# A change to a kernel

A Trainium2 kernel in Tile. Each change is traced through the code before it is run; then its result is given, and at the end why.

## The inputs

From the reference program:

~~~python
D_MODEL = 1024
BATCH = 1
SEQ = 2048
DEPTH = 1
D_MIX = D_MODEL
HEAD_DIM = 64
ATTN_WIDTH = D_MIX // 2
ATTN_HEADS = ATTN_WIDTH // HEAD_DIM
CONV_DIM = D_MIX - ATTN_WIDTH
CONV_GROUPS = 8
CONV_K = 3
D_FF = 2816
BLOCK_Q = 128
EPS = 1e-6
N_MOD = 6
IN_SPLITS = (ATTN_WIDTH, 2 * ATTN_WIDTH, 3 * ATTN_WIDTH, 3 * ATTN_WIDTH + ATTN_HEADS,
             3 * ATTN_WIDTH + ATTN_HEADS + CONV_DIM, 3 * ATTN_WIDTH + ATTN_HEADS + 2 * CONV_DIM)
D_IN = 3 * ATTN_WIDTH + ATTN_HEADS + 3 * CONV_DIM
kernel_name = "hymba_fox_shortconv_convffn_adaln"
_drawn_inputs = setup_inputs
def setup_inputs(seed: int = 0) -> dict:
    key = jax.random.key(seed)
    ks = jax.random.split(key, 16)
    f32 = jnp.float32
    nrm = lambda k, shape, std: jax.random.normal(k, shape, f32) * std
    return {
        "x": nrm(ks[0], (BATCH, SEQ, D_MODEL), 1.0),
        "c": nrm(ks[1], (BATCH, D_MODEL), 1.0),
        "w_ada": nrm(ks[2], (DEPTH, D_MODEL, N_MOD * D_MODEL), 0.5 * D_MODEL ** -0.5),
        "b_ada": nrm(ks[3], (DEPTH, N_MOD * D_MODEL), 0.02),
        "norm1_g": 1.0 + nrm(ks[4], (DEPTH, D_MODEL), 0.02),
        "w_in": nrm(ks[5], (DEPTH, D_MODEL, D_IN), D_MODEL ** -0.5),
        "b_forget": jax.random.uniform(ks[6], (DEPTH, ATTN_HEADS), f32, 1.0, 4.0),
        "q_norm_g": 1.0 + nrm(ks[7], (DEPTH, HEAD_DIM), 0.02),
        "k_norm_g": 1.0 + nrm(ks[8], (DEPTH, HEAD_DIM), 0.02),
        "conv_mix_w": nrm(ks[9], (DEPTH, CONV_K, CONV_DIM), CONV_K ** -0.5),
        "w_out": nrm(ks[10], (DEPTH, D_MIX, D_MODEL), D_MIX ** -0.5),
        "norm2_g": 1.0 + nrm(ks[11], (DEPTH, D_MODEL), 0.02),
        "w_up": nrm(ks[12], (DEPTH, D_MODEL, 2 * D_FF), D_MODEL ** -0.5),
        "ffn_conv_w": nrm(ks[13], (DEPTH, CONV_K, 2 * D_FF), CONV_K ** -0.5),
        "w_down": nrm(ks[14], (DEPTH, D_FF, D_MODEL), D_FF ** -0.5),
    }
def setup_inputs(seed=0):
    import zlib
    import numpy as np
    out = dict(_drawn_inputs(seed))
    spreads = {}
    factors = {'norm1_g': 6.038,
     'q_norm_g': 200.0,
     'k_norm_g': 200.0,
     'norm2_g': 63.172,
     'b_forget': 57.136}
    for name, (base, spread) in spreads.items():
        noise = np.random.default_rng([zlib.crc32(name.encode()), seed]).standard_normal(out[name].shape)
        drawn = base * np.exp(spread * noise) if base else spread * noise
        out[name] = __import__('jax').numpy.asarray(drawn.astype(out[name].dtype))
    for name, factor in factors.items():
        out[name] = (out[name] * factor).astype(out[name].dtype)
    return out
~~~

## The kernel

This version passes the check below. Parts that the changes do not touch are left out, as marked.

~~~python
from contextlib import ExitStack
from itertools import chain
import concourse.bass as bass
import concourse.tile as tile
from concourse import mybir
from concourse.masks import make_identity
from concourse._compat import with_exitstack
F32 = mybir.dt.float32
F32R = mybir.dt.float32r
F16 = mybir.dt.float16
BF16 = mybir.dt.bfloat16
I32 = mybir.dt.int32
AF = mybir.ActivationFunctionType
ALU = mybir.AluOpType
AX = mybir.AxisListType
PSUM = bass.MemoryType.PSUM
DRAM = bass.MemoryType.DRAM
P = 128
S = 2048
D = 1024
H = 8
DH = 64
AW = 512
CD = 512
DFF = 2816
NT = S // P
KD = D // P
# ... lines 28 to 32 left out
WU = (NT + 1) * P
WB = 9
# ... lines 35 to 38 left out
LINES = 528
NTEMP = 7
@with_exitstack
def kernel_body(
# ... lines 43 to 46 left out
    w_ada: bass.AP,
    b_ada: bass.AP,
    norm1_g: bass.AP,
    w_in: bass.AP,
    b_forget: bass.AP,
# ... lines 52 to 60 left out
):
    nc = tc.nc
    V, A, G, T = nc.vector, nc.scalar, nc.gpsimd, nc.tensor
    x, c, out = x[0], c[0:1], out[0]
    w_ada, b_ada, w_in, w_out, w_up, w_down = w_ada[0], b_ada[0:1], w_in[0], w_out[0], w_up[0], w_down[0]
    b_forget, ffn_conv_w, conv_mix_w = b_forget[0:1], ffn_conv_w[0], conv_mix_w[0]
    const = ctx.enter_context(tc.tile_pool(name="const", bufs=1))
    edge = ctx.enter_context(tc.tile_pool(name="edge", bufs=1, side="right"))
    edge.tile([P, 120], F32, name="edge")
    dram = ctx.enter_context(tc.tile_pool(name="dram", bufs=1, space=DRAM))
# ... lines 71 to 74 left out
    v_sc = dram.tile([S, AW], F32, name="v_sc")
    v16_sc = dram.tile([4, S, 2, P], F16, name="v16_sc")
    nf_sc = dram.tile([H, S], F32, name="nf_sc")
    m_at = [dram.tile([P, S], F32, name=f"m_at{i}") for i in range(4)]
    m_cv = [dram.tile([P, S], F32, name=f"m_cv{i}") for i in range(4)]
    x1_sc = [dram.tile([P, D], F32, name=f"x1_sc{i}") for i in range(NT)]
    y_op = {n: [dram.tile([P, D], F32, name=f"y_{n}_{j}") for j in range(NJ)] for n in ("b11", "b21", "b22", "t1", "t2", "t3", "t4")}
    w_sc = [dram.tile([P, 2 * D], F32, name=f"w_sc{j}") for j in range(NJ)]
    up_sc = [dram.tile([P, 7 * D], F16, name=f"up_sc{i}") for i in range(NPAIR)]
# ... lines 84 to 87 left out
    ones = const.tile([P, P], F32, name="ones")
    V.memset(ones, 1.0)
    maskb = const.tile([P, P], BF16, name="maskb")
    V.memset(maskb, 0.0)
    G.affine_select(out=maskb, in_=maskb, pattern=[[-1, P]], compare_op=ALU.is_ge, fill=NEG, base=0, channel_multiplier=1)
    cst = const.tile([P, P], F32, name="cst")
    g2n = const.tile([P, KD], F32, name="g2n")
    fcw = const.tile([P, 132], F32, name="fcw")
    a1 = const.tile([P, KD], F32, name="a1")
    sh1 = const.tile([P, KD], F32, name="sh1")
    a2 = const.tile([P, KD], F32, name="a2")
    sh2 = const.tile([P, KD], F32, name="sh2")
    cact = const.tile([P, KD], F32, name="cact")
# ... lines 101 to 103 left out
    gates = const.tile([P, 2 * D], F32, name="gates")
    halo = const.tile([P, 2 * NPAIR, 2], F32, name="halo")
    G.memset(halo, 0.0)
    bf_b = const.tile([P, H], F32, name="bf_b")
    fg = const.tile([P, H, NT], F32, name="fg")
    vmax = const.tile([P, NT], F32, name="vmax")
# ... lines 110 to 115 left out
        yield V.tensor_scalar(b, v.bitcast(I32), 1, None, op0=ALU.logical_shift_right)
# ... lines 117 to 122 left out
    def rsqrt(*args):
        for _ in rsqrt_steps(*args):
            pass
    def pool_copy(dst, src):
        G.tensor_scalar(dst, src, 1.0, 0.0, op0=ALU.mult, op1=ALU.add)
    K = tc.keep_in_program_order
    def mm3(acc, ah, al, bh, bl, first, last, pin=True):
        for a, b, st, sp in ((ah, bh, first, False), (ah, bl, False, False), (al, bh, False, last)):
            ins = T.matmul(acc, lhsT=a, rhs=b, start=st, stop=sp)
            if pin:
                K(ins)
    st = ExitStack()
    end = ctx.enter_context(ExitStack())
    with ExitStack() as ph:
        wpool = ph.enter_context(tc.tile_pool(name="wpool", bufs=8))
        ps_t = ph.enter_context(tc.tile_pool(name="ps_t", bufs=2, space=PSUM))
        ps_m = ph.enter_context(tc.tile_pool(name="ps_m", bufs=6, space=PSUM))
        h_hi = [[None] * 4 for _ in range(KD)]
        h_lo = [[None] * 4 for _ in range(KD)]
        def alloc_h(pool, chunks):
            for k in range(KD):
                for i in chunks:
                    t = pool.tile([P, 1024], F16, name=f"h{k}_{i}")
                    h_hi[k][i], h_lo[k][i] = t[:, 0:512], t[:, 512:1024]
        scales = wpool.tile([P, 8], F32, name="scales", bufs=1)
        rh = scales[:, 0:1]
        def power_of_two(pool, m, s, top):
            n = m.shape[1]
            pt = pool.tile([P, 512], F32, tag="tr", name="pt")
            K(T.transpose(pt[0:n, 0:P], m, ident))
            top = top[0:n, 0:n]
            K(V.tensor_reduce(top[:, 0:1], pt[0:n, 0:P], axis=AX.X, op=ALU.max))
            K(V.tensor_scalar(top, ident[0:n, 0:n], top[:, 0:1], None, op0=ALU.mult))
            yield
            pt = pool.tile([P, 512], F32, tag="tr", name="pt")
            K(T.matmul(pt[:, 0:n], lhsT=ones[0:n, :], rhs=top, start=True, stop=True))
# ... lines 159 to 163 left out
        def unscale(rw, both, inv):
            V.tensor_tensor(both, rw, rh, op=ALU.mult)
            V.reciprocal(inv, both)
        junk_w = wpool.tile([P, LINES], BF16, name="junk_w", bufs=1)
        def weigh(raw, n, at):
            A.activation(junk_w[:, 0:n], raw, AF.Abs, accum_out=at)
        def scaled_split(pair, raw, scale):
            hi, lo = pair
            A.activation(hi, raw, AF.Copy, scale=scale)
            V.scalar_tensor_tensor(lo, raw, scale, hi, op0=ALU.mult, op1=ALU.subtract)
        def weight_group(srcs, shape, tag, at_once=1):
            n = len(srcs)
            g = wpool.tile([P, 16], F32, tag="group", name="group", bufs=3)
            rw, both, inv, eps, m, top = g[:, 0:1], g[:, 1:2], g[:, 2:3], g[:, 3:4], g[:, 4:5], g[:, 5:6]
            sums = g[:, 8 : 8 + n]
            raws, pairs = [], []
            def steps():
                for src in srcs:
                    raws.append(wpool.tile([P, LINES], F32, tag="wr", name="wr")[:, 0:512])
                    nc.sync.dma_start(raws[-1].rearrange("p (k n) -> p k n", n=shape[-1]) if len(shape) == 3 else raws[-1], src)
                yield
                for i, raw in enumerate(raws):
                    weigh(raw, 512, sums[:, i : i + 1])
                    if i % 2:
                        yield
                V.tensor_reduce(m, sums, axis=AX.X, op=ALU.max)
                chain = power_of_two(ps_t, m, rw, top)
                next(chain)
                yield
                yield
                next(chain, None)
                unscale(rw, both, inv)
                V.scalar_tensor_tensor(eps, both, EPS, both, op0=ALU.mult, op1=ALU.mult)
                yield
                for n, raw in enumerate(raws, 1):
                    t = wpool.tile([P, 2 * LINES], F16, tag=tag, name=tag)
                    pair = t[:, 0:512], t[:, 512:1024]
                    scaled_split(pair, raw, rw)
                    pairs.append([p.rearrange("p (k n) -> p k n", n=shape[-1]) if len(shape) == 3 else p for p in pair])
# ... lines 203 to 206 left out
            return pairs, (inv, eps), steps()
        def columns_of(col, tag):
            return weight_group([w_in[k * P : (k + 1) * P, col : col + AW] for k in range(KD)], [P, AW], tag)
        def conv_group(j):
            return weight_group(
                [
                    w_in[hf * 512 : (hf + 1) * 512, col + j * P : col + (j + 1) * P].rearrange("(k p) n -> p k n", p=P)
                    for col in (3 * AW + H, 3 * AW + H + 2 * CD, 3 * AW + H + CD) for hf in range(2)
                ],
                [P, 4, P], ("wh", "wl")[j % 2], 2 if j else 1,
            )
        with ExitStack() as pa:
            ap = pa.enter_context(tc.tile_pool(name="ap", bufs=1, side="right"))
            wap = tc.tile_pool(name="wap", bufs=4)
            wap_pool = wap.__enter__()
            sm = ap.tile([P, P], F32, name="sm")
            sm2 = ap.tile([P, P], F32, name="sm2")
            sm3 = ap.tile([P, P], F32, name="sm3")
            V.memset(sm, 0.0)
            V.memset(sm3, 0.0)
            rows = lambda v: v.rearrange("a (r k) -> (a r) k", k=P)
            nc.sync.dma_start(sm[64:72, :], rows(c))
            nc.sync.dma_start(sm[0:48, :], rows(b_ada))
            nc.sync.dma_start(sm[48:56, :], rows(norm1_g))
            x_t = []
            hap = tc.tile_pool(name="ha", bufs=1, side="right")
            ha = hap.__enter__()
            hf0 = [ha.tile([P, 512], F32, name=f"hf{k}") for k in range(KD)]
            h0 = [[ha.tile([P, 512], F32R, name=f"h{e}{k}") for e in "hl"] for k in range(KD)]
            wsum = ap.tile([P, KD], F32, name="wsum")
            wv16 = []
            def load_x(ch):
                for i in range(4 * ch, 4 * ch + 4):
                    x_t.append(ap.tile([P, D], F32, tag="x", name="x_t", bufs=8))
                    nc.sync.dma_start(x_t[i], x[i * P : (i + 1) * P, :])
            load_x(0)
            pt = ps_t.tile([P, 512], F32, tag="tr", name="pt")
            T.transpose(pt[:, 0:P], sm, ident)
            V.tensor_copy(cst[:, 0:72], pt[:, 0:72])
            cc = cst[:, 64:72]
            ce = ap.tile([P, KD], F32, name="ce")
            A.activation(ce, cc, AF.Exp, scale=-1.0)
            V.tensor_scalar(ce, ce, 1.0, None, op0=ALU.add)
            V.reciprocal(ce, ce)
            V.tensor_tensor(cact, cc, ce, op=ALU.mult)
# ... lines 252 to 315 stand in the diff
                    pool_copy(h_hi[k][ch], hf32)
                    K(V.tensor_tensor(h_lo[k][ch], hf32, h_hi[k][ch], op=ALU.subtract))
                    return
                K(A.activation(h0[k][0], hf32, AF.Copy))
                return lambda: K(V.tensor_tensor(h0[k][1], hf32, h0[k][0].bitcast(F32), op=ALU.subtract))
            def value_products(pv, ch, t, k):
                ah, al = [h[:, t * P : (t + 1) * P] for h in ((h_hi[k][ch], h_lo[k][ch]) if ch else h0[k])]
                for n in range(2):
                    bh, bl = [w[:, n * 260 : (n + 1) * 260] for w in (wv16 if ch else wv)[k]]
                    mm3(pv[n][:, 0:260], ah, al, bh, bl, k == 0, k == KD - 1)
            hs = scales[:, 2:4]
            hm = scales[:, 4:6]
            htop = scales[:, 6:8]
            def first_scales():
                t, u = [ap.tile([P, KD], F32, tag=n, name="abs") for n in ("abs_a", "abs_s")]
                for src, dst in ((a1, t), (sh1, u)):
                    K(V.tensor_scalar(dst, src, -1.0, None, op0=ALU.mult))
                    K(V.tensor_tensor(dst, dst, src, op=ALU.max))
                K(V.scalar_tensor_tensor(t, t, 32.0, u, op0=ALU.mult, op1=ALU.add))
                K(V.tensor_reduce(hm[:, 0:1], t, axis=AX.X, op=ALU.max))
                K(V.tensor_reduce(hm[:, 1:2], wsum, axis=AX.X, op=ALU.max))
                yield
                chain = power_of_two(ps_t, hm, hs, htop)
                next(chain)
                yield
                next(chain, None)
                K(V.tensor_copy(rh, hs[:, 0:1]))
                K(V.tensor_scalar(a1, a1, rh, None, op0=ALU.mult))
                K(V.tensor_scalar(sh1, sh1, rh, None, op0=ALU.mult))
                yield
                for k in range(KD):
                    t = ap.tile([P, 2 * LINES], F16, tag="wv", name="wv16", bufs=8)
                    pair = t[:, 0 : AW + H], t[:, LINES : LINES + AW + H]
                    scaled_split(pair, rv[k], hs[:, 1:2])
                    wv16.append(pair)
                    if k == 3:
                        yield
                unscale(hs[:, 1:2], hm[:, 0:1], hm[:, 1:2])
                yield
            def pin(norms):
                for ins in norms:
# ... lines 357 to 387 stand in the diff
            for i, g in enumerate((q_norm_g, k_norm_g)):
                for j in range(2):
                    nc.sync.dma_start(sm3[84 + i : 85 + i, j * DH : (j + 1) * DH], g)
            fr = rows(ffn_conv_w)
            nc.sync.dma_start(sm2, fr[0:P, :])
            nc.sync.dma_start(sm3[86:90, :], fr[P:132, :])
            for ch in range(4):
                if ch == 2:
                    load_x(3)
                    for g, col in ((0, 2 * D), (1, 5 * D)):
                        nc.sync.dma_start(gates[:, g * D : (g + 1) * D], b_ada[0, col : col + D].partition_broadcast(P))
                for t in range(4):
                    i = ch * 4 + t
                    if (ch, t) == (2, 1):
                        pin(normalize(3))
                    if i < 3:
                        pv = early[i]
                    else:
                        pv = [ps_m.tile([P, 512], F32, tag="mm", name="pv") for _ in range(2)]
                        for k in range(KD):
# ... lines 408 to 427 stand in the diff
                    if i == 5:
                        hap.__exit__(None, None, None)
                        alloc_h(ph.enter_context(tc.tile_pool(name="hc", bufs=1)), (2, 3))
                    if i == 4:
                        w_k, u_k, group = columns_of(AW, "wh")
                    if i >= 4:
                        next(group)
                    if i >= 12:
                        next(group)
            pt = ps_t.tile([P, 512], F32, tag="tr", name="pt")
            T.transpose(pt[:, 0:P], sm3, ident)
            T.transpose(pt[:, P : 2 * P], sm2, ident)
            V.tensor_copy(cst[:, 72:90], pt[:, 72:90])
            V.tensor_copy(g2n, pt[:, 56:64])
            V.tensor_copy(fcw[:, 0:P], pt[:, P : 2 * P])
            V.tensor_copy(fcw[:, P:132], pt[:, 86:90])
            V.tensor_scalar(gq[:, 0:1], cst[:, 84:85], 0.125, None, op0=ALU.mult)
            V.tensor_copy(gq[:, 1:2], cst[:, 85:86])
        bp = ph.enter_context(tc.tile_pool(name="bp", bufs=2))
        loads = tc.tile_pool(name="lp", bufs=1, side="right")
        lp = loads.__enter__()
        n = [P, P]
        f2 = fg.rearrange("p h t -> p (h t)")
        e_ = bp.tile(n, F32, tag="e_", name="e_", bufs=1)
        s_ = bp.tile(n, F32, tag="s_", name="s_", bufs=1)
        p_ = bp.tile(n, F32, tag="p_", name="p_", bufs=1)
        V.tensor_scalar(e_, f2, -1.0, None, op0=ALU.mult)
        V.tensor_tensor(e_, e_, f2, op=ALU.max)
        A.activation(e_, e_, AF.Exp, scale=-1.0)
        V.tensor_scalar(s_, e_, 2.0, None, op0=ALU.add)
        V.reciprocal(s_, s_)
        V.tensor_tensor(s_, s_, e_, op=ALU.mult)
        V.tensor_tensor(e_, s_, s_, op=ALU.mult)
        V.tensor_scalar(p_, e_, 1.0 / 17, None, op0=ALU.mult)
        for m in range(7, 0, -1):
            V.scalar_tensor_tensor(p_, p_, 1.0 / (2 * m + 1), e_, op0=ALU.add, op1=ALU.mult)
        V.scalar_tensor_tensor(p_, p_, 1.0, s_, op0=ALU.add, op1=ALU.mult)
        V.tensor_scalar(e_, f2, 0.0, None, op0=ALU.min)
        V.scalar_tensor_tensor(f2, p_, -2.0, e_, op0=ALU.mult, op1=ALU.add)
        tri = bp.tile(n, F32, tag="p_", name="tri", bufs=1)
        G.affine_select(out=tri, in_=ones, pattern=[[1, P]], compare_op=ALU.is_ge, fill=0.0, base=0, channel_multiplier=-1)
        blk = bp.tile([P, H, NT], F32, tag="s_", name="blk", bufs=1)
        G.affine_select(
            out=blk, in_=ones.rearrange("p (h t) -> p h t", h=H), pattern=[[-NT, H], [0, NT]],
            compare_op=ALU.is_ge, fill=0.0, base=0, channel_multiplier=1,
        )
        G.affine_select(
            out=blk, in_=blk, pattern=[[NT, H], [1, NT]], compare_op=ALU.is_gt, fill=0.0, base=0, channel_multiplier=-1,
        )
        G.affine_select(
            out=blk, in_=blk, pattern=[[NT, H], [0, NT]], compare_op=ALU.is_ge, fill=0.0, base=NT - 1,
# ... lines 479 to 481 left out
        def running_sum():
            pc = ps_t.tile([P, 512], F32, tag="tr", name="pc")
            K(T.matmul(pc[:, 0:P], lhsT=f2, rhs=tri, start=True, stop=True))
            V.tensor_copy(cum, pc[:, 0:P])
        def running_offset():
            po = ps_t.tile([P, 512], F32, tag="tr", name="po")
            K(T.matmul(po[:, 0:1], lhsT=blk.rearrange("p h t -> p (h t)"), rhs=cum[:, P - 1 : P], start=True, stop=True))
# ... lines 489 to 494 left out
        def largest_gains():
            pt = ps_t.tile([P, 512], F32, tag="tr", name="pt")
            K(T.transpose(pt[0:2, 0:P], gq, ident))
            V.tensor_reduce(gm[:, 0:1], pt[0:2, 0:P], axis=AX.X, op=ALU.max, apply_absolute_value=True)
            V.tensor_scalar(gm, ident[0:2, 0:2], gm[:, 0:1], 8.0, op0=ALU.mult, op1=ALU.mult)
        def gain_scales():
            pt = ps_t.tile([P, 512], F32, tag="tr", name="pt")
            K(T.matmul(pt[:, 0:2], lhsT=ones[0:2, :], rhs=gm, start=True, stop=True))
# ... lines 503 to 513 left out
        def largest_value():
            vm = bp.tile([P, 1], F32, name="vm", bufs=1)
            V.tensor_reduce(vm, vmax, axis=AX.X, op=ALU.max)
            pt = ps_t.tile([P, 512], F32, tag="tr", name="pt")
            K(T.transpose(pt[0:1, 0:P], vm, ident))
            V.tensor_reduce(vr, pt[0:1, 0:P], axis=AX.X, op=ALU.max)
        def value_scale():
            pt = ps_t.tile([P, 512], F32, tag="tr", name="pt")
            K(T.matmul(pt[:, 0:1], lhsT=ones[0:1, :], rhs=vr, start=True, stop=True))
# ... lines 523 to 528 left out
        def value_tile(i):
            vt = bp.tile([P, AW], F32, tag="tf", name="vt")
            nc.sync.dma_start(vt, v_sc[i * P : (i + 1) * P, :])
            def split():
                vo = bp.tile([P, H, P], F16, tag="th", name="vo")
                v3 = vt.rearrange("p (h d) -> p h d", d=DH)
                A.activation(vo[:, :, 0:DH], v3, AF.Copy, scale=vs)
                V.scalar_tensor_tensor(vo[:, :, DH:P], v3, vs, vo[:, :, 0:DH], op0=ALU.mult, op1=ALU.subtract)
# ... lines 537 to 542 left out
        def value_tiles(i):
            if splits:
                splits.pop()()
            if i < NT:
                splits.append(value_tile(i))
        def project(w, units, col, gain, dst_hi, dst_lo, hooks, lull, group):
            def finish(i, qn):
                pt = ps_t.tile([P, 512], F32, tag="tr", name="pt")
                for j in range(4):
                    K(T.transpose(
# ... lines 553 to 557 left out
                A.activation(tf, pt, AF.Copy, scale=gain)
                pool_copy(th, tf)
                V.tensor_tensor(tl, tf, th, op=ALU.subtract)
# ... lines 561 to 563 left out
            for i in range(NT):
                ch, t = divmod(i, 4)
                acc = ps_m.tile([P, 512], F32, tag="mm", name="acc")
                for k in range(KD):
                    ah, al = h_hi[k][ch][:, t * P : (t + 1) * P], h_lo[k][ch][:, t * P : (t + 1) * P]
                    mm3(acc, ah, al, w[k][0], w[k][1], k == 0, k == KD - 1)
                    if k == 3 and lull[0] <= i < lull[1]:
                        magnitudes()
                    if k == MID and len(normed) == 3:
                        finish(*normed.pop(0))
                next(group)
                a3 = acc.rearrange("p (h d) -> p h d", d=DH)
                sq = bp.tile([P, 512], F32, tag="z", name="sq")
                A.activation(sq, acc, AF.Square)
                r = bp.tile([P, 16], F32, tag="r", name="r")[:, 0:H]
                V.tensor_reduce(r, sq.rearrange("p (h d) -> p h d", d=DH), axis=AX.X, op=ALU.add)
                V.tensor_scalar(r, r, 1.0 / DH, units[1], op0=ALU.mult, op1=ALU.add)
                rsqrt(bp, r, H, "rq")
                qn = bp.tile([P, H, DH], F32, tag="qn", name="qn", bufs=4)
                V.tensor_tensor(qn, a3, r.unsqueeze(2).broadcast_to([P, H, DH]), op=ALU.mult)
                normed.append((i, qn))
# ... lines 585 to 590 left out
            def finish_last():
                finish(*normed.pop(0))
# ... lines 593 to 595 left out
        def load_ada(m):
            col, q = (3, 4, 2, 5)[m // 4] * D, m % 4
            wms = [lp.tile([P, 256], F32, tag="wm", name="wm", bufs=16) for _ in range(KD)]
            for k, wm in enumerate(wms):
                nc.sync.dma_start(wm, w_ada[k * P : (k + 1) * P, col + q * 256 : col + (q + 1) * 256])
            return col, q, wms
        def modulate(col, q, wms):
            acc = bp.tile([P, 256], F32, tag="mo", name="mo", bufs=2)
            for k, wm in enumerate(wms):
                if k == 0:
                    V.tensor_scalar(acc, wm, cact[:, 0:1], None, op0=ALU.mult)
                else:
                    V.scalar_tensor_tensor(acc, wm, cact[:, k : k + 1], acc, op0=ALU.mult, op1=ALU.add)
            def columns():
                pm = ps_t.tile([P, 512], F32, tag="tr", name="pm")
                for u in range(2):
                    K(T.matmul(
                        pm[:, u : u + 1], lhsT=acc[:, u * P : (u + 1) * P], rhs=ones[:, 0:1], start=True, stop=True
                    ))
                j = q * 2
                if col == 3 * D:
# ... lines 617 to 622 left out
            def rows():
                o = (0 if col == 2 * D else D) + q * 256
                pm = ps_t.tile([P, 512], F32, tag="tr", name="pm")
                K(T.matmul(pm[:, 0:256], lhsT=ones, rhs=acc, start=True, stop=True))
                V.tensor_tensor(gates[:, o : o + 256], pm[:, 0:256], gates[:, o : o + 256], op=ALU.add)
            return columns if col in (3 * D, 4 * D) else rows
        pieces, ahead = [], []
        def piece():
            if pieces:
                pieces.pop(0)()
            if ahead:
                pieces.append(modulate(*ahead.pop(0)))
            if taken[1] < 16:
                ahead.append(load_ada(taken[1]))
# ... lines 637 to 640 left out
        def magnitudes():
            while len(up_tiles) == 3 or seen[0] == 88 and up_tiles:
                n, t = up_tiles.pop(0)
                K(A.activation(t, t, AF.Abs, accum_out=l1[:, n : n + 1]))
            if seen[0] < 88:
# ... lines 646 to 649 left out
                up_tiles.append((n, t))
                seen[0] += 1
        def down_sums():
            todo = []
            def load(j):
                ab = [lp.tile([P, D], F32, tag="wd", name="wd", bufs=4) for _ in range(2)]
                for e, w in enumerate(ab):
                    K(nc.sync.dma_start(w, w_down[(2 * j + e) * P : (2 * j + e + 1) * P, :]))
                todo.append(ab)
            def keep(j, n, src0, src1, op):
                t = lp.tile([P, 512], F32, tag="ws", name="ws", bufs=6)
                K(V.tensor_tensor(t, src0, src1, op=op))
                kept.append(lambda: K(nc.sync.dma_start(w_sc[j][:, n * 512 : (n + 1) * 512], t)))
                return t
            ws = bp.tile([P, 2 * NJ], F32, name="wsum", bufs=1)
            junk = bp.tile([P, D], BF16, name="junk", bufs=1)
# ... lines 666 to 668 left out
            for j in range(NJ):
                if j + 1 < NJ:
                    load(j + 1)
                while kept:
                    kept.pop(0)()
                wide = todo.pop(0)
                (a11, a21), (a12, a22) = [[w[:, 0:512], w[:, 512:1024]] for w in wide]
                s1 = keep(j, 0, a21, a22, ALU.add)
                yield
                keep(j, 2, a11, a21, ALU.subtract)
                s2 = keep(j, 1, s1, a11, ALU.subtract)
                yield
                keep(j, 3, a12, s2, ALU.subtract)
                for e in range(2):
                    w = wide.pop(0)
                    K(A.activation(junk, w, AF.Abs, accum_out=ws[:, 2 * j + e : 2 * j + e + 1]))
                yield
            K(V.tensor_reduce(bf_b[:, 0:1], ws, axis=AX.X, op=ALU.max))
            while True:
                while kept:
                    kept.pop(0)()
                yield
        wsums = down_sums()
        def up_scales():
            m = bp.tile([P, 2], F32, name="m", bufs=1)
            t, u = [bp.tile([P, KD], F32, tag=n, name="abs", bufs=1) for n in ("p_", "s_")]
# ... lines 695 to 698 left out
            V.tensor_reduce(m[:, 0:1], t, axis=AX.X, op=ALU.max)
            V.tensor_reduce(m[:, 1:2], l1, axis=AX.X, op=ALU.max)
            yield
            pt = ps_t.tile([P, 512], F32, tag="tr", name="pt")
            K(T.transpose(pt[0:2, 0:P], m, ident))
            V.tensor_reduce(gm[:, 0:1], pt[0:2, 0:P], axis=AX.X, op=ALU.max)
            V.tensor_scalar(gm, ident[0:2, 0:2], gm[:, 0:1], None, op0=ALU.mult)
            yield
            pt = ps_t.tile([P, 512], F32, tag="tr", name="pt")
            K(T.matmul(pt[:, 0:2], lhsT=ones[0:2, :], rhs=gm, start=True, stop=True))
# ... lines 709 to 720 left out
        w_q, u_q, group = columns_of(0, "wl")
        last_k = project(w_k, u_k, AW, gq[:, 1:2], k_hi, k_lo, {0: largest_gains, 1: gain_scales, 3: running_sum, 4: running_offset, 7: largest_value, 9: value_scale}, (0, 13), group)
        convs = [conv_group(0)]
        last_q = project(w_q, u_q, 0, gq[:, 0:1], q_hi, q_lo, {0: last_k, 1: last_k, 2: last_k, 3: piece, 6: piece, 9: piece, 12: piece, 15: piece}, (2, 15), convs[0][2])
        def load_head(h):
            pr, r0 = h // 2, (h % 2) * DH
            r1 = r0 + DH
            tiles, steps = [], []
            load = lambda *a: steps.append(lambda: nc.sync.dma_start(*a))
            for tag, srcs in (("kh", (k_hi,)), ("qs", (q_hi, q_lo)), ("kl", (k_lo,))):
                t = sp.tile([P, S], F16, tag=tag, name=tag)
                for n, src in enumerate(srcs):
                    load(t[n * DH : (n + 1) * DH, :], src[r0:r1, pr, :])
                tiles.append(t)
            t = sp.tile([P, S], F32, tag="nf", name="nf")
            load(t, nf_sc[h].partition_broadcast(P))
            for k in (tiles[0], tiles[2]):
                steps.append(lambda k=k: K(G.tensor_scalar(k[DH:P, :], k[0:DH, :], 1.0, 0.0, op0=ALU.mult, op1=ALU.add)))
            return (*tiles, t), steps
        for j in range(4):
            w, (inv, _), _ = convs[j]
            w = {name: w[2 * n : 2 * n + 2] for n, name in enumerate("xcb")}
            if j < 3:
                convs.append(conv_group(j + 1))
            zp = None
            for ch in range(4):
                if j == 3 and ch == 2:
                    loads.__exit__(None, None, None)
                    sp = st.enter_context(tc.tile_pool(name="sp", bufs=2, side="right"))
                    head, steps = load_head(0)
                    for step in steps:
                        step()
                pr = {}
                for name in ("x", "c", "b"):
                    pr[name] = ps_m.tile([P, 512], F32, tag="mm", name="pr")
                    for k in range(KD):
                        wh, wl = w[name][k // 4]
                        mm3(pr[name], wh[:, k % 4, :], wl[:, k % 4, :], h_hi[k][ch], h_lo[k][ch], k == 0, k == KD - 1)
                        if (j, ch, k) == (0, 0, MID):
                            last_q()
                    if j < 3 or (ch, name) == (0, "x"):
                        magnitudes()
                    if j < 3:
                        next(convs[j + 1][2])
                    next(wsums)
                z = bp.tile([P, LINES], F32, tag="z", name="z")[:, 0:514]
                if ch == 0:
                    G.memset(z[:, 0:2], 0.0)
                else:
                    G.tensor_copy(z[:, 0:2], zp[:, 512:514])
                A.activation(z[:, 2:514], pr["x"], AF.Copy, scale=inv)
                V.scalar_tensor_tensor(z[:, 2:514], pr["c"], inv, z[:, 2:514], op0=ALU.mult, op1=ALU.mult)
                zp = z
                if j or ch:
                    piece()
                if (j, ch) == (3, 0):
                    scales = up_scales()
                elif j == 3:
                    next(scales)
                bt = bp.tile([P, 512], F32, tag="qn", name="bt", bufs=4)
                A.activation(bt, pr["b"], AF.Copy, scale=inv)
                y = bp.tile([P, 512], F32, tag="tf", name="y")
                cw = [cst[:, 72 + 4 * m + j : 73 + 4 * m + j] for m in range(3)]
                G.tensor_scalar(y, z[:, 0:512], cw[0], None, op0=ALU.mult)
# ... lines 785 to 787 left out
                V.tensor_reduce(vmax[:, 4 * j + ch : 4 * j + ch + 1], y, axis=AX.X, op=ALU.max, apply_absolute_value=True)
                nc.scalar.dma_start(m_cv[j][:, ch * 512 : (ch + 1) * 512], y)
# ... lines 790 to 792 left out
    def raw_tile():
        return fq.tile([P, 1024], F32, tag="raw", name="raw", bufs=4)
    def pair_tiles():
        return (
            fq.tile([P, 1024], F32R, tag="hi", name="hi", bufs=4),
            fq.tile([P, 1024], F32R, tag="lo", name="lo", bufs=4),
        )
    def halves(tiles):
        return [[t[:, n * 512 : (n + 1) * 512] for t in tiles] for n in range(2)]
    order = (4, 5, 6, 7, 0, 1, 2, 3)
    wo, kept, src, wps, mp = {}, {}, {}, {}, {}
    def load_out(n):
# ... lines 805 to 810 left out
        return (
            lambda: K(G.tensor_tensor(t, t, gates[:, n0 : n0 + 512], op=ALU.mult)),
            lambda: K(A.activation(wo["junk"][:, 0:512], t, AF.Abs, accum_out=sums[:, n : n + 1])),
        )
    def out_scales(pool):
        K(V.tensor_reduce(om[:, 0:1], vmax, axis=AX.X, op=ALU.max))
        K(V.scalar_tensor_tensor(om[:, 0:1], vi, 32768.0, om[:, 0:1], op0=ALU.mult, op1=ALU.max))
        K(V.tensor_reduce(om[:, 1:2], sums, axis=AX.X, op=ALU.max))
        yield
        gm = rim[0:2, 22:24]
        pt = pool.tile([P, 512], F32, tag="x", name="pt")
        K(T.transpose(pt[0:2, 0:P], om, ident))
        top = rim[0:2, 24:25]
        K(V.tensor_reduce(top, pt[0:2, 0:P], axis=AX.X, op=ALU.max))
        K(V.tensor_tensor(gm, ident[0:2, 0:2], top.broadcast_to([2, 2]), op=ALU.mult))
        yield
        pt = pool.tile([P, 512], F32, tag="x", name="pt")
        K(T.matmul(pt[:, 0:2], lhsT=ones[0:2, :], rhs=gm, start=True, stop=True))
# ... lines 829 to 831 left out
        K(V.tensor_scalar(b0, b1, 0x7F800000, None, op0=ALU.bitwise_and))
        K(V.reciprocal(s1, s0))
        K(V.tensor_scalar(b0, b1, 0x7F800000, None, op0=ALU.bitwise_and))
        K(V.tensor_scalar(osc, s0, 16384.0, None, op0=ALU.mult))
# ... lines 836 to 843 left out
    def scaled_pair(tile, raw, scale):
        hi, lo = tile[:, 0:512], tile[:, 512:1024]
        K(A.activation(hi, raw, AF.Copy, scale=scale))
        K(V.scalar_tensor_tensor(lo, raw, scale, hi, op0=ALU.mult, op1=ALU.subtract))
        return hi, lo
    def prepare(Q, hf, i):
        k = order[i]
        if Q == 0:
            if (hf, i // 2) not in wps:
                wps[hf, i // 2] = fq.tile([P, 2048], F16, tag=("hi", "lo")[hf], name="wp", bufs=4)
# ... lines 854 to 859 left out
    def mixed(pool):
        todo = [(Q, hf, i) for Q in range(4) for hf in range(2) for i in range(8)]
        early = pool.tile([P, 4096], F16, tag="at", name="early")
# ... lines 863 to 868 left out
        for n, (Q, hf, i) in enumerate(todo):
# ... lines 870 to 883 left out
            if i == 0:
                acc = [ps_d.tile([P, 512], F32, tag="d", name="acc") for _ in range(4)]
# ... lines 886 to 899 left out
    with ExitStack() as ph:
        cs = ph.enter_context(tc.tile_pool(name="cs", bufs=6))
        cp = ph.enter_context(tc.tile_pool(name="cp", bufs=2))
# ... lines 903 to 924 left out
        def product(g):
            if len(products) > g:
                return
            while len(products) < min(g + GROUP, len(chunks)):
                h, u, _, i, c0, cw, last = chunks[len(products)]
# ... lines 930 to 938 left out
        def scores(un):
# ... lines 940 to 945 left out
            while taken[0] < len(chunks) and chunks[taken[0]][:2] == (un["h"], un["u"]):
                _, _, p, i, c0, cw, last = chunks[taken[0]]
# ... lines 948 to 962 left out
        def weights(un):
# ... lines 964 to 970 left out
            un["wide"] = wide = cp.tile([P, 2, WU - WB * P], F16, tag="wide", name="wide", bufs=3)
        def turn(un):
# ... lines 973 to 976 left out
            wide = un["wide"]
# ... lines 978 to 989 left out
            def rest():
                tl, pt, th = late.pop(0)
                K(V.tensor_tensor(tl, pt, th, op=ALU.subtract))
# ... lines 993 to 1044 left out
                    tm = cp.tile([P, 1024], F32, tag="wide", name="tm", bufs=3)[:, 0:512]
# ... lines 1046 to 1053 left out
        for s in range(H * nu + 8):
            h, u = divmod(s, nu)
            run = []
            if h < H:
                if u == 0:
                    steps = []
# ... lines 1060 to 1081 left out
            if s == H * nu:
                st.close()
                fq = end.enter_context(tc.tile_pool(name="fq", bufs=2, side="right"))
                ps_d = end.enter_context(tc.tile_pool(name="ps_d", bufs=4, space=PSUM, side="right"))
# ... lines 1086 to 1102 left out
    with ExitStack() as ph:
        fp = ph.enter_context(tc.tile_pool(name="fp", bufs=1))
# ... lines 1105 to 1132 left out
        def operand_scales():
            rim = part["rim"]
            m, gm, top, sc, inv = rim[:, 24:26], rim[0:2, 28:30], rim[0:2, 32:33], rim[:, 36:38], rim[:, 40:41]
# ... lines 1136 to 1162 left out
        def norm2(Q):
            if Q == 0:
                part["rim"] = fp.tile([P, 96], F32, name="rim2")
            ss = fp.tile([P, 16], F32, tag="ss", name="ss", bufs=2)[:, 0:4]
# ... lines 1167 to 1179 left out
            for k in range(4):
                if Q % 2 == 0:
                    for n, name in enumerate(("b11", "b21")):
                        h = columns(Q, 4 * n + k)
                        hi, lo = pair(name, k)
# ... lines 1185 to 1225 left out
        def norm2_late(Q):
            ss = fp.tile([P, 16], F32, tag="ss", name="ss", bufs=2)[:, 0:4]
# ... lines 1228 to 1244 left out
            if Q % 2 == 0:
                for k in range(4):
                    for n, name in enumerate(("b11", "b21")):
# ... lines 1248 to 1252 left out
                        hi, lo = pair(name, k)
# ... lines 1254 to 1292 left out
            for k in range(4):
                first = turn(Q, k)
# ... lines 1295 to 1309 left out
        add = lambda o, a, b: K(V.tensor_tensor(o, a, b, op=ALU.add))
# ... lines 1311 to 1317 left out
            raws = [raw_tile() if i else fp.tile([P, 1024], F32, tag="first", name="raw", bufs=2) for _ in range(2)]
# ... lines 1319 to 1379 left out
        def split_pair(raw):
            hi, lo = pair_tiles()
# ... lines 1382 to 1385 left out
        def split_scaled(raw):
            hi, lo = [fq.tile([P, 2048], F16, tag=t, name=t, bufs=4)[:, 0:1024] for t in ("hi", "lo")]
# ... lines 1388 to 1396 left out
        def load_operands(hv, p, j):
            w, y = plan[p]
            raw = raw_tile()
# ... lines 1400 to 1429 left out
                t12 = fq.tile([P, 1024], F32, tag="lo", name="t12", bufs=4)
# ... lines 1431 to 1436 left out
            t34 = fq.tile([P, 1024], F32, tag="lo", name="t34", bufs=4)
# ... lines 1438 to 1445 left out
        def up(hv):
# ... lines 1447 to 1474 left out
                y = fq.tile([P, 1024], F32, tag="hi", name="y", bufs=4)
# ... lines 1476 to 1481 left out
            for i in range(NPAIR):
                o11, o12, os2, os4, os3, o22, os1 = ops
                flush()
                X, Y, Z = [
# ... lines 1486 to 1535 left out
        def down(hv, side):
# ... lines 1537 to 1552 left out
            inv = part["rim"][:, 40:41]
# ... lines 1554 to 1559 left out
            def rest():
                if not spare:
                    g = fp.tile([P, 1024], F32, tag="first", name="g", bufs=2)
                    spare.extend((g[:, 0:512], g[:, 512:1024]))
                return spare.pop(0)
# ... lines 1565 to 1597 left out
            for e, (p, j) in enumerate(todo):
# ... lines 1599 to 1619 left out
                if j == 0 and p in (0, 2, 3, 5):
                    acc = banks({0: "dddd", 2: "uuud", 3: "dddu", 5: "uudd"}[p])
                if j != NJ - 2:
                    for t in range(4):
                        c = slice(t * P, (t + 1) * P)
                        for jj in (j,) if j < NJ - 1 else (j - 1, j):
                            yh, yl, wh, wl = pairs[p, jj]
# ... lines 1627 to 1637 left out
        steps = {Q: (norm2 if Q < 2 else norm2_late)(Q) for Q in range(4)}
        weights = first_weights()
        early = chain(steps[0], (None for _ in range(1)), steps[1], weights)
        for n, _ in enumerate(mix, 8):
            if n >= 17 and n % 8 != 7:
                next(early, None)
        for _ in early:
# ... lines 1645 to 1650 left out
def kernel(**inputs):
# ... lines 1652 to 1658 left out
    for name in _INS:
        a = _np.ascontiguousarray(inputs[name])
        arrays[f"in_{name}_dram"] = a
        args.append(nc.dram_tensor(f"in_{name}_dram", a.shape, _mybir.dt.from_np(a.dtype), kind="ExternalInput").ap())
    for i, (shape, dtype) in enumerate(_OUTS):
        dt = _mybir.dt.from_np(_np.dtype(dtype))
        args.append(nc.dram_tensor(f"out_{i}_dram", shape, dt, kind="ExternalOutput").ap())
# ... lines 1666 to 1669 left out
~~~

## The check

Each version is built for the chip and then run in the instruction-level simulator with its race detector on. The run must end, and the outputs must be finite and agree with the reference within bounds. A version can fail by a data race, a semaphore race, a deadlock, NaN or inf, wrong values, a read of memory that it has not written, or a refusal by the build. The simulator fills memory that was never written with NaN and refuses most reads of bytes that still belong to an earlier tile. Tile gives a tile its slot at its first write; tiles of one tag take their slots in the order in which the code first writes them, while other ready work may be reordered; a deadlock over slots is found when the kernel is built. The race detector takes semaphore waits and drains, with what follows from them, as order. Queue order serves between TensorE's matmuls and transposes, except in the row-tile case below; on another engine it does not order a compute instruction's write after an earlier compute instruction's read, whatever the distance. It also counts as data races, when nothing orders them, two engines on one PSUM bank and 32-partition quadrant, reads included; two matmuls from different row tiles of one tiling mode into one bank and quadrant; and two Pool instructions in which different Q7 cores both read or both write the same 16 partitions, the cores being counted from each operand's start partition. A wait on an engine's compute instruction covers its earlier compute instructions. Most reads of SBUF or PSUM bytes last written under another tensor's name are refused, padding included.

## Change 1, to the kernel above

~~~diff
--- before.py
+++ after.py
@@ -252,64 +252,85 @@
             bg = ap.tile([P, KD], F32, name="bg")
             V.scalar_tensor_tensor(bg, cst[:, KD : 2 * KD], 1.0, cst[:, 48:56], op0=ALU.add, op1=ALU.mult)
             wv, rv = [], []
-            def modulation(j, other=()):
-                other = iter(other)
-                pmod = ps_t.tile([P, 512], F32, tag="tr", name="pmod")
-                wa = wap_pool.tile([P, KD, 2 * P], F32, tag="wa", name="wa")
-                for s in range(2):
-                    nc.sync.dma_start(
-                        wa[:, :, s * P : (s + 1) * P],
-                        w_ada[:, s * D + j * P : s * D + (j + 1) * P].rearrange("(k p) n -> p k n", p=P),
-                    )
-                raw = wpool.tile([P, LINES], F32, tag="wr", name="wvr")[:, 0 : AW + H]
-                rv.append(raw)
-                nc.sync.dma_start(raw, w_in[j * P : (j + 1) * P, 2 * AW : 3 * AW + H])
-                acc = [wap_pool.tile([P, 2 * P], F32, tag=f"mo{e}", name="acc", bufs=2) for e in range(2)]
+            groups = [(0,), (1, 2), (3, 4), (5, 6), (7,)]
+            wide = []
+            def load_group(js):
+                n = len(js) * P
+                tiles = [wap_pool.tile([P, KD * 2 * P], F32, tag="wa", name="wa").rearrange("p (k n) -> p k n", n=2 * n) for _ in js]
+                rows_of = KD // len(js)
+                for e, wa in enumerate(tiles):
+                    for s in range(2):
+                        c0 = s * D + js[0] * P
+                        nc.sync.dma_start(
+                            wa[:, :, s * n : (s + 1) * n],
+                            w_ada[e * rows_of * P : (e + 1) * rows_of * P, c0 : c0 + n].rearrange("(k p) n -> p k n", p=P),
+                        )
+                wide.append([wa[:, k, :] for wa in tiles for k in range(rows_of)])
+                for j in js:
+                    raw = wpool.tile([P, LINES], F32, tag="wr", name="wvr")[:, 0 : AW + H]
+                    rv.append(raw)
+                    nc.sync.dma_start(raw, w_in[j * P : (j + 1) * P, 2 * AW : 3 * AW + H])
+            def modulation(js, lows):
+                wa, n = wide.pop(0), len(js) * P
+                acc = [ap.tile([P, LINES], F32, tag="wv", name="acc", bufs=8)[:, 0 : 2 * n] for _ in range(2)]
                 for k in range(KD):
                     a = acc[k % 2]
                     if k < 2:
-                        K(V.tensor_scalar(a, wa[:, k, :], cact[:, k : k + 1], None, op0=ALU.mult))
+                        K(V.tensor_scalar(a, wa[k], cact[:, k : k + 1], None, op0=ALU.mult))
                     else:
-                        K(V.scalar_tensor_tensor(a, wa[:, k, :], cact[:, k : k + 1], a, op0=ALU.mult, op1=ALU.add))
-                    for _ in range(2):
-                        for ins in other:
-                            K(ins)
-                            break
-                for ins in other:
-                    K(ins)
-                for s in range(2):
-                    for e in range(2):
-                        K(T.matmul(
-                            pmod[:, s : s + 1], lhsT=acc[e][:, s * P : (s + 1) * P], rhs=ones[:, 0:1], start=e == 0, stop=e == 1
-                        ))
+                        K(V.scalar_tensor_tensor(a, wa[k], cact[:, k : k + 1], a, op0=ALU.mult, op1=ALU.add))
+                    if k in (4, 6) and lows:
+                        lows.pop(0)()
+                pmod = ps_t.tile([P, 512], F32, tag="tr", name="pmod")
+                for m, j in enumerate(js):
+                    for s in range(2):
+                        for e in range(2):
+                            c0 = s * n + m * P
+                            K(T.matmul(
+                                pmod[:, 2 * m + s : 2 * m + s + 1], lhsT=acc[e][:, c0 : c0 + P], rhs=ones[:, 0:1],
+                                start=e == 0, stop=e == 1,
+                            ))
+                return pmod
+            def modulated(j, pmod):
                 K(A.activation(sh1[:, j : j + 1], pmod[:, 0:1], AF.Identity, bias=cst[:, j : j + 1]))
                 K(A.activation(
                     a1[:, j : j + 1], pmod[:, 1:2], AF.Identity,
                     bias=bg[:, j : j + 1], scale=cst[:, 48 + j : 49 + j],
                 ))
-                hi, lo = [wpool.tile([P, LINES], F32R, tag=t, name=t)[:, 0 : AW + H] for t in ("wh", "wl")]
-                A.activation(hi, raw, AF.Copy)
-                V.tensor_tensor(lo, raw, hi.bitcast(F32), op=ALU.subtract)
-                weigh(raw, AW + H, wsum[:, j : j + 1])
-                wv.append((hi, lo))
+            def value_weights(js):
+                for j in js:
+                    raw = rv[j]
+                    hi, lo = [wpool.tile([P, LINES], F32R, tag=t, name=t)[:, 0 : AW + H] for t in ("wh", "wl")]
+                    K(A.activation(hi, raw, AF.Copy))
+                    K(V.tensor_tensor(lo, raw, hi.bitcast(F32), op=ALU.subtract))
+                    wv.append((hi, lo))
+                for j in js:
+                    K(A.activation(junk_w[:, 0 : AW + H], rv[j], AF.Abs, accum_out=wsum[:, j : j + 1]))
             def normalize(ch):
                 ss = ap.tile([P, 16], F32, tag="ss", name="ss", bufs=2)[:, 0:4]
                 for t in range(4):
                     i = ch * 4 + t
                     junk = ap.tile([P, D], BF16, tag="junk", name="junk")
                     K(A.activation(junk, x_t[i], AF.Square, accum_out=ss[:, t : t + 1]))
+                    if ch == 1 and t == 1:
+                        yield
+                if ch == 1:
+                    yield
                 yield V.tensor_scalar(ss, ss, 1.0 / D, EPS, op0=ALU.mult, op1=ALU.add)
                 yield from rsqrt_steps(ap, ss, 4, "r")
                 for t in range(4):
                     i = ch * 4 + t
                     if ch < 1 and t % 2:
-                        G.tensor_scalar(x_t[i], x_t[i], ss[:, t : t + 1], 0.0, op0=ALU.mult, op1=ALU.add)
+                        K(A.activation(x_t[i], x_t[i], AF.Copy, scale=ss[:, t : t + 1]))
                     else:
                         K(V.tensor_scalar(x_t[i], x_t[i], ss[:, t : t + 1], None, op0=ALU.mult))
-            def transpose_in(ch, k):
+            def turned_in(ch, k):
                 pt = ps_t.tile([P, 512], F32, tag="tr", name="pt")
                 for t in range(4):
                     K(T.transpose(pt[:, t * P : (t + 1) * P], x_t[ch * 4 + t][:, k * P : (k + 1) * P], ident))
+                return pt
+            def transpose_in(ch, k, pt=None):
+                pt = pt or turned_in(ch, k)
                 hf32 = ap.tile([P, 512], F32, tag="hf", name="hf32", bufs=2) if ch else hf0[k]
                 K(A.activation(hf32, pt, AF.Identity, bias=sh1[:, k : k + 1], scale=a1[:, k : k + 1]))
                 if ch:
@@ -357,31 +378,52 @@
                     K(ins)
             early = [[ps_m.tile([P, 512], F32, tag="mm", name="pv") for _ in range(2)] for _ in range(3)]
             first = first_scales()
-            for k in range(KD + 2):
-                if k < KD:
-                    modulation(k, () if k else normalize(0))
-                if 0 < k <= KD:
-                    if k == KD:
+            def first_products(k, steps=()):
+                for t in range(3):
+                    value_products(early[t], 0, t, k)
+                    if t in steps:
                         next(first)
-                    rest()
-                if k < KD:
-                    rest = transpose_in(0, k)
-                if k == KD - 1:
-                    load_x(1)
-                    load_x(2)
-                    next(first)
-                if k == KD:
-                    norms = normalize(1)
+            norms = normalize(1)
+            for js in groups:
+                load_group(js)
+            load_x(1)
+            load_x(2)
+            pin(normalize(0))
+            lows, done = [], []
+            turned = turned_in(0, 0)
+            for js in groups:
+                pmod = modulation(js, lows)
+                if js == (7,):
+                    value_weights(js)
                     next(norms)
-                if k >= 2:
-                    for t in range(3):
-                        value_products(early[t], 0, t, k - 2)
-                        if k == KD and t == 1:
-                            next(first)
+                for m, j in enumerate(js):
+                    modulated(j, pmod[:, 2 * m : 2 * m + 2])
+                    lows.append(transpose_in(0, j, turned))
+                    if j + 1 < KD:
+                        turned = turned_in(0, j + 1)
+                    if done:
+                        first_products(done.pop(0))
+                if js != (7,):
+                    value_weights(js)
+                done += js
+            next(first)
+            next(first)
+            next(norms)
+            lows.pop(0)()
+            first_products(7, (0,))
             wap.__exit__(None, None, None)
             alloc_h(ph.enter_context(tc.tile_pool(name="hb", bufs=1)), (0, 1))
+            def read_values(i, pv):
+                vt = ap.tile([P, AW], F32, tag="vt", name="vt", bufs=2)
+                inv = hm[:, 1:2] if i >= 4 else 1.0
+                K(A.activation(vt[:, 0:260], pv[0][:, 0:260], AF.Copy, scale=inv))
+                K(A.activation(vt[:, 260:AW], pv[1][:, 0:252], AF.Copy, scale=inv))
+                K(V.scalar_tensor_tensor(fg[:, :, i], pv[1][:, 252:260], inv, bf_b, op0=ALU.mult, op1=ALU.add))
+                K(V.tensor_reduce(vmax[:, i : i + 1], vt, axis=AX.X, op=ALU.max, apply_absolute_value=True))
+                nc.scalar.dma_start(v_sc[i * P : (i + 1) * P, :], vt)
+            read_values(0, early[0])
+            pin(norms)
             next(first)
-            pin(norms)
             nc.sync.dma_start(bf_b, b_forget[0].partition_broadcast(P))
             nc.sync.dma_start(sm3[56:64, :], rows(norm2_g))
             nc.sync.dma_start(sm3[72:84, :], rows(conv_mix_w))
@@ -408,20 +450,15 @@
                             value_products(pv, ch, t, k)
                             if (i, k) == (3, 0):
                                 next(first)
-                            turned = {3: 1, 6: 2, 11: 3}
-                            if i in turned and k >= 4:
-                                transpose_in(turned[i], k - 4)
-                            elif i - 1 in turned and k < 4:
-                                transpose_in(turned[i - 1], k + 4)
+                            chunk_at = {3: 1, 6: 2, 11: 3}
+                            if i in chunk_at and k >= 4:
+                                transpose_in(chunk_at[i], k - 4)
+                            elif i - 1 in chunk_at and k < 4:
+                                transpose_in(chunk_at[i - 1], k + 4)
                             elif (i, k) == (4, 4):
                                 pin(normalize(2))
-                    vt = ap.tile([P, AW], F32, tag="vt", name="vt", bufs=2)
-                    inv = hm[:, 1:2] if ch else 1.0
-                    K(A.activation(vt[:, 0:260], pv[0][:, 0:260], AF.Copy, scale=inv))
-                    K(A.activation(vt[:, 260:AW], pv[1][:, 0:252], AF.Copy, scale=inv))
-                    K(V.scalar_tensor_tensor(fg[:, :, i], pv[1][:, 252:260], inv, bf_b, op0=ALU.mult, op1=ALU.add))
-                    K(V.tensor_reduce(vmax[:, i : i + 1], vt, axis=AX.X, op=ALU.max, apply_absolute_value=True))
-                    nc.scalar.dma_start(v_sc[i * P : (i + 1) * P, :], vt)
+                    if i:
+                        read_values(i, pv)
                     if i in (4, 5):
                         for k in range(4 * t, 4 * t + 4):
                             scaled_split((h_hi[k][0], h_lo[k][0]), hf0[k], rh)
~~~

### Trace

1. Hunks in order.
 - `modulation(j)` becomes `load_group(js)` plus `modulation(js, lows)`, `modulated` and `value_weights`. They touch `wa` (4 bufs), `wr` (8), `ap` tag `wv` (8), `ps_t` tag `tr` (2), `wh`/`wl`, `wsum`, `sh1` and `a1`.
 - `normalize` gains two bare yields for chunk 1, and its Pool scaling moves to ScalarE.
 - `transpose_in` is split into `turned_in` and the reading part.
 - The main loop over `KD + 2` becomes a loop over `groups`, with lists `lows` and `done`, then a tail with `first_products(7, (0,))`.
 - `read_values(i, pv)` is new. It is called for tile 0 ahead of the sync loads, and in the main loop under `if i:`.
 - `turned` is renamed `chunk_at` in the main loop.

2. `load_group` shapes. Every `wa` tile holds `KD * 2 * P` = 2048 fp32, 8 KiB. With one member n = 128, so the view is 8 by 256 and `rows_of` = 8. With two members n = 256, so the view is 4 by 512 and `rows_of` = 4, with e = 0 covering rows 0 to 511 and e = 1 rows 512 to 1023. For js = (1, 2), s = 0 reads columns 128 to 383 and s = 1 reads 1152 to 1407. `wide` gets 8 row slices either way. In (7,), columns 896 to 1023 and 1920 to 2047 lie inside w_ada. Indices close.

3. Do the `wa` slots deadlock? The tiles number 1+2+2+2+1 = 8 over 4 slots. Groups 0, 1 and the first half of group 2 load at once. The fifth tile waits for group 0's `modulation`, which needs group 0's tile and `cact` and is pinned behind `normalize(0)`, whose x loads are issued ahead. Each later tile waits for an earlier group only. `load_x(2)` writes x tiles 8 to 11 into the slots of tiles 0 to 3, waiting for `turned_in(0, 7)`. That needs chunk 0 of x and `normalize(0)`, nothing queued on sync behind it. `wr` needs 8 tiles and has 8. No cycle.

4. `acc` now shares tag `wv` with `wv16`. An `acc` is `LINES` fp32 = 2112 bytes, and a `wv16` tile is 2 * 528 fp16 = 2112 bytes. The widest use is 2n = 512 of 528 columns. Ten `acc` tiles are first written, each released by its matmuls, before the eight `wv16` tiles. The former `mo0`/`mo1` tiles disappear, so space does not grow there. Closed.

5. `ps_t` with two slots, in first-write order: turned0, pmod(0), turned1, pmod(1,2), turned2, turned3, pmod(3,4). turned1 needs a slot while pmod(0) or turned0 is held; `modulated(0, ...)` and the hf32 activation both come before it. turned3 needs a slot while pmod(1,2) or turned2 is held; `modulated(2, ...)` and `transpose_in(0, 2, turned)` both come before it. The last group leaves no turned tile open, and `power_of_two` follows. No cycle.

6. pmod columns: each j uses 2m and 2m+1, each a two-matmul group with `start=e == 0`. Groups run one after another. The Trainium skill's PSUM page says a later `first_mm` clears bits, not data, in the bank, and each column's group is complete before the next starts, so the sums survive. `modulated` takes `pmod[:, 2 * m : 2 * m + 2]`, sh from column 0 and a from column 1. Right.

7. Does each low part exist before its product? Group (0,) appends low0. Group (1,2) pops low0 at k = 4 and finds `lows` empty at k = 6. Group (3,4) pops low1 and low2, (5,6) pops low3 and low4, (7,) pops low5 and low6. The tail `lows.pop(0)()` takes low7. All eight are written, each before the product that would use it.

8. Are all eight products issued? Group (0,): `done` is empty, then [0]. Group (1,2): j = 1 issues `first_products(0)`, j = 2 finds it empty; then [1, 2]. Group (3,4): products 1 and 2; then [3, 4]. Group (5,6): products 3 and 4; then [5, 6]. Group (7,): a single trip issues product 5, leaving [6], then `done += js` gives [6, 7]. The tail issues only `first_products(7, (0,))`. Nothing pops 6. For i < 3 the main loop takes `pv = early[i]` and adds no products. So v and forget logits of token tiles 0 to 2 lack rows 768 to 895 of the contraction. That is a finite, certain error: one eighth of the sum in 384 tokens.

9. The `first` generator. Two nexts give hm and the transpose half; the third, inside `first_products(7, (0,))` after t = 0, rescales `a1` and `sh1` after the last `transpose_in(0, 7)`. The fourth splits rows 0 to 3, and the fifth at (3, 0) splits rows 4 to 7 and runs `unscale`. `wsum` is complete, since `value_weights((7,))` precedes the first next. Closed.

10. `norms`: at group (7,) the first next does squares for t = 0, 1, the second next does t = 2, 3, and `pin(norms)` gets only instructions from there. The bare yields hand nothing to `K`. In `normalize(0)` they are skipped. The ScalarE Copy with a `[P, 1]` scale in SBUF is a legal operand, in place on `x_t`.

11. `read_values(0, early[0])` operands. `vt` is a fresh tile, `early[0]` is written by matmuls and `inv` is 1.0. The third instruction is `V.scalar_tensor_tensor(fg[:, :, i], pv[1][:, 252:260], inv, bf_b, op0=ALU.mult, op1=ALU.add)`. Who writes `bf_b` before it? It is allocated by `bf_b = const.tile([P, H], F32, name="bf_b")` with no memset printed after it.

12. Its first printed writer is `nc.sync.dma_start(bf_b, b_forget[0].partition_broadcast(P))`, which now stands after `read_values(0, early[0])`, `pin(norms)` and `next(first)`. Dependencies follow the code's order, so the DMA becomes a write after that read, never its producer. Before the change the first read was in the main loop, behind the DMA. Lines 110 to 115 are left out, but the load stays as the printed source of `b_forget`, and none of the other printed lines before it writes `bf_b`. So the read at i = 0 meets memory never written.

13. The main loop: `if i:` skips only tile 0, and `chunk_at` keeps the same contents as the old dict. `hm[:, 1:2]` is still read only for i >= 4, after `unscale` at (3, 0). Closed.

14. Weighing. Two faults are certain on every schedule: product 6 is never issued (step 8), and `bf_b` is read ahead of its only load (step 12). The second is met as soon as tile 0's forget logits are formed, long before any output could be compared; the simulator's NaN fill would otherwise carry it into `fg`. Slots, shapes and the semaphore order give no earlier stop. The forecast is a read of unwritten memory, with wrong values behind it.

Verdict before the run: it reads memory that it has not written, or goes out of bounds (chance of passing: 2 in 100).

### Result

The version read memory that it had not written, or went out of bounds.

~~~text
RuntimeError: Attempt to read data for sbuf tensor bf_b_231 (id: 21) accessed memory that's uninitialized
~~~

## Trying a fix

Step 12 found this: `bf_b_231` is the const tile `bf_b`, read by `read_values(0, early[0])` before its load. The load must precede that call. Step 8's missing product 6 is mended too, by issuing `first_products(6)` before product 7.

~~~diff
--- before.py
+++ after.py
@@ -411,4 +411,5 @@
             next(norms)
             lows.pop(0)()
+            first_products(6)
             first_products(7, (0,))
             wap.__exit__(None, None, None)
@@ -422,8 +423,8 @@
                 K(V.tensor_reduce(vmax[:, i : i + 1], vt, axis=AX.X, op=ALU.max, apply_absolute_value=True))
                 nc.scalar.dma_start(v_sc[i * P : (i + 1) * P, :], vt)
+            nc.sync.dma_start(bf_b, b_forget[0].partition_broadcast(P))
             read_values(0, early[0])
             pin(norms)
             next(first)
-            nc.sync.dma_start(bf_b, b_forget[0].partition_broadcast(P))
             nc.sync.dma_start(sm3[56:64, :], rows(norm2_g))
             nc.sync.dma_start(sm3[72:84, :], rows(conv_mix_w))
~~~

The load becomes the producer of `bf_b` for tile 0, and all eight products enter each early sum between `start` at 0 and `stop` at 7. Low part 6 is written in `modulation` of group (7,), and `wv[6]` exists by then. No tile or slot is added. The failed run already got past the build, so a deadlock is unlikely; what remains is a fault that the early stop hid, such as a race in the new order. Chance of passing: 88 in 100.

The patched version passed the check.

The run confirms that the two edits together pass; it was not run on a chip. The moved load cures the read of `bf_b`. `first_products(6)` completes the early sums by the code, but no run tested that edit alone. Both keep the change. Product 6 now stands in the tail behind the transpose that the second `next(first)` issues; the matmul of `power_of_two` comes only with the third `next(first)`, inside `first_products(7, (0,))`.

## Why change 1 failed

The deciding rule is that memory must be written before it is read; it comes from the check. Tile takes dependencies from the order in which the code issues instructions, so a load placed after a read cannot supply it. Before the change, each read of `bf_b` as the forget bias stood in the main loop, behind its load.

The second fault has its own rule: a sum split over `KD` products is complete only when each is issued. Before the change, `k - 2` ran over 0 to 7.

The code settles the chip too. Without the moved load, the first token tile's forget logits would be formed from whatever those SBUF bytes held, without `b_forget`, and no wait would repair that (not run).

The trace in hindsight. The forecast was right. Steps 11 and 12 decided it by asking who writes `bf_b` before its first read. The recount of step 8 holds as well: the loop over `groups` issues products 0 to 5 and the tail issues 7. That fault has no result of its own, since the failing run stopped earlier and the patched version mended both at once. Step 12 rested partly on left-out lines 110 to 115; the message settles that they do not write `bf_b`. The patched version's pass supports the slot and shape closures of steps 2 to 5.

To carry over. When a loop's first iteration is hoisted into a helper called earlier, list each operand the helper reads and check that whatever writes it is still traced before the call. When work is queued in a list, count pushes against pops to the last trip.
